# Matmul cost estimate in the build-time scheduler, and the transpose-bank rotation shared by the attention value product and head finish

A Trainium2 kernel in raw Bass, reviewed for correctness before it was run.

## The reference

~~~python
import jax, jax.numpy as jnp
from jax import lax
import numpy as np
import math
D_MODEL = 1024
BATCH = 1
SEQ = 2048
DEPTH = 1
D_MIX = D_MODEL
D_A = D_MIX // 4
D_B = D_MIX // 4
D_C = D_MIX // 2
A_HEADS = 4
A_HEAD_DIM = D_A // A_HEADS
SGU_CHUNK = 128
CONV_WIDTH = 31
C_HEADS = 4
C_HEAD_DIM = D_C // C_HEADS
HGRN_CHUNK = 64
LN_EPS = 1e-5
DEEPNORM_ALPHA = (2 * DEPTH) ** 0.25
DEEPNORM_BETA = (8 * DEPTH) ** -0.25
SPLIT_SIZES = (D_A, D_A, D_A, D_B, D_B, D_B, D_C, D_C, D_C, D_C)
D_IN = 3 * D_A + 3 * D_B + 4 * D_C
def _layernorm(x, g, b):
    xf = x.astype(jnp.float32)
    mu = jnp.mean(xf, axis=-1, keepdims=True)
    var = jnp.mean(jnp.square(xf - mu), axis=-1, keepdims=True)
    return ((xf - mu) * lax.rsqrt(var + LN_EPS)).astype(x.dtype) * g + b
def _sgu_mixer(u, v, ln_g, ln_b, w_s, b_s):
    u = jax.nn.gelu(u)
    v = _layernorm(jax.nn.gelu(v), ln_g, ln_b)
    bsz, seq, _ = v.shape
    n_chunks = seq // SGU_CHUNK
    vc = v.reshape(bsz, n_chunks, SGU_CHUNK, A_HEADS, A_HEAD_DIM)
    causal = jnp.tril(jnp.ones((SGU_CHUNK, SGU_CHUNK), dtype=bool))
    w = jnp.where(causal[None], w_s, 0)
    mixed = jnp.einsum('hts,bnshd->bnthd', w, vc) + b_s.T[None, None, :, :, None]
    return u * mixed.reshape(bsz, seq, D_A)
def _conv_module(val, glu_gate, w_dw, b_dw, ln_g, ln_b):
    h = val * jax.nn.sigmoid(glu_gate)
    h = lax.conv_general_dilated(
        h, w_dw[:, None, :], window_strides=(1,),
        padding=[(CONV_WIDTH - 1, 0)],
        dimension_numbers=('NWC', 'WIO', 'NWC'),
        feature_group_count=D_B) + b_dw
    h = _layernorm(h, ln_g, ln_b)
    return jax.nn.silu(h)
def _hgrn2_mixer(q, f_logit, i, lb, norm_g):
    bsz, seq, _ = q.shape
    out_dtype = q.dtype
    f = lb + (1.0 - lb) * jax.nn.sigmoid(f_logit.astype(jnp.float32))
    log_f = jnp.log(f)
    k = 1.0 - f
    qf = jax.nn.silu(q.astype(jnp.float32))
    vf = i.astype(jnp.float32)
    n_chunks = seq // HGRN_CHUNK
    def to_chunks(t):
        return t.reshape(bsz, n_chunks, HGRN_CHUNK, C_HEADS, C_HEAD_DIM).transpose(1, 0, 3, 2, 4)
    causal = jnp.tril(jnp.ones((HGRN_CHUNK, HGRN_CHUNK), dtype=bool))
    def step(state, inp):
        qc, kc, vc, gc = inp
        b = jnp.cumsum(gc, axis=2)
        diff = b[:, :, :, None, :] - b[:, :, None, :, :]
        decay = jnp.exp(jnp.where(causal[None, None, :, :, None], diff, -jnp.inf))
        scores = jnp.einsum('bhtd,bhsd,bhtsd->bhts', qc, kc, decay)
        o_intra = jnp.einsum('bhts,bhsv->bhtv', scores, vc)
        o_inter = jnp.einsum('bhtd,bhdv->bhtv', qc * jnp.exp(b), state)
        b_last = b[:, :, -1:, :]
        new_state = (jnp.exp(b_last[:, :, 0, :])[..., None] * state
                     + jnp.einsum('bhsd,bhsv->bhdv', kc * jnp.exp(b_last - b), vc))
        return new_state, o_intra + o_inter
    state0 = jnp.zeros((bsz, C_HEADS, C_HEAD_DIM, C_HEAD_DIM), jnp.float32)
    _, o = lax.scan(step, state0, (to_chunks(qf), to_chunks(k), to_chunks(vf), to_chunks(log_f)))
    o = o.transpose(1, 0, 3, 2, 4).reshape(bsz, seq, C_HEADS, C_HEAD_DIM)
    o = o * lax.rsqrt(jnp.mean(jnp.square(o), axis=-1, keepdims=True) + LN_EPS)
    return o.reshape(bsz, seq, D_C).astype(out_dtype) * norm_g
def _hybrid_layer(x, w_in, sgu_ln_g, sgu_ln_b, sgu_w, sgu_b, conv_w, conv_b,
                  conv_ln_g, conv_ln_b, lb, hgrn_norm_g, w_out, post_ln_g, post_ln_b):
    h = jnp.einsum('bsd,de->bse', x, w_in)
    offsets = np.cumsum(SPLIT_SIZES)[:-1].tolist()
    a_u, a_v, a_g, b_val, b_glu, b_g, c_q, c_f, c_i, c_g = jnp.split(h, offsets, axis=-1)
    y_a = _sgu_mixer(a_u, a_v, sgu_ln_g, sgu_ln_b, sgu_w, sgu_b) * jax.nn.silu(a_g)
    y_b = _conv_module(b_val, b_glu, conv_w, conv_b, conv_ln_g, conv_ln_b) * jax.nn.silu(b_g)
    y_c = _hgrn2_mixer(c_q, c_f, c_i, lb, hgrn_norm_g) * jax.nn.silu(c_g)
    y = jnp.concatenate([y_a, y_b, y_c], axis=-1)
    y = jnp.einsum('bse,ed->bsd', y, w_out)
    return _layernorm(DEEPNORM_ALPHA * x + y, post_ln_g, post_ln_b)
def first_inputs(seed: int = 0) -> dict:
    key = jax.random.key(seed)
    ks = jax.random.split(key, 16)
    f32 = jnp.float32
    nrm = lambda k, shape, s: jax.random.normal(k, shape, f32) * s
    x = jax.random.normal(ks[0], (BATCH, SEQ, D_MODEL), f32)
    w_in = nrm(ks[1], (DEPTH, D_MODEL, D_IN), D_MODEL ** -0.5)
    sgu_ln_g = 1.0 + nrm(ks[2], (DEPTH, D_A), 0.02)
    sgu_ln_b = nrm(ks[3], (DEPTH, D_A), 0.02)
    sgu_w = nrm(ks[4], (DEPTH, A_HEADS, SGU_CHUNK, SGU_CHUNK), 0.5 * SGU_CHUNK ** -0.5)
    sgu_b = 1.0 + nrm(ks[5], (DEPTH, A_HEADS, SGU_CHUNK), 0.02)
    conv_w = nrm(ks[6], (DEPTH, CONV_WIDTH, D_B), CONV_WIDTH ** -0.5)
    conv_b = nrm(ks[7], (DEPTH, D_B), 0.01)
    conv_ln_g = 1.0 + nrm(ks[8], (DEPTH, D_B), 0.02)
    conv_ln_b = nrm(ks[9], (DEPTH, D_B), 0.02)
    hgrn_lb = nrm(ks[10], (DEPTH, D_C), 0.1)
    hgrn_norm_g = 1.0 + nrm(ks[11], (DEPTH, D_C), 0.02)
    w_out = nrm(ks[12], (DEPTH, D_MIX, D_MODEL), DEEPNORM_BETA * D_MIX ** -0.5)
    post_ln_g = 1.0 + nrm(ks[13], (DEPTH, D_MODEL), 0.02)
    post_ln_b = nrm(ks[14], (DEPTH, D_MODEL), 0.02)
    return {"x": x, "w_in": w_in, "sgu_ln_g": sgu_ln_g, "sgu_ln_b": sgu_ln_b,
            "sgu_w": sgu_w, "sgu_b": sgu_b, "conv_w": conv_w, "conv_b": conv_b,
            "conv_ln_g": conv_ln_g, "conv_ln_b": conv_ln_b, "hgrn_lb": hgrn_lb,
            "hgrn_norm_g": hgrn_norm_g, "w_out": w_out, "post_ln_g": post_ln_g,
            "post_ln_b": post_ln_b}
def first_block(x, w_in, sgu_ln_g, sgu_ln_b, sgu_w, sgu_b, conv_w, conv_b, conv_ln_g,
              conv_ln_b, hgrn_lb, hgrn_norm_g, w_out, post_ln_g, post_ln_b):
    gamma = jax.nn.softmax(hgrn_lb.astype(jnp.float32), axis=0)
    lower_bounds = jnp.cumsum(gamma, axis=0) - gamma[0:1]
    for l in range(DEPTH):
        x = _hybrid_layer(x, w_in[l], sgu_ln_g[l], sgu_ln_b[l], sgu_w[l], sgu_b[l],
                          conv_w[l], conv_b[l], conv_ln_g[l], conv_ln_b[l],
                          lower_bounds[l], hgrn_norm_g[l], w_out[l], post_ln_g[l], post_ln_b[l])
    return x
_first_inputs = first_inputs
def first_inputs(seed=0):
    import zlib
    import numpy as np
    out = dict(_first_inputs(seed))
    spreads = {}
    factors = {'sgu_ln_g': 8.0,
     'sgu_ln_b': 8.0,
     'sgu_b': 8.0,
     'conv_b': 8.0,
     'conv_ln_g': 8.0,
     'conv_ln_b': 8.0,
     'hgrn_norm_g': 8.0,
     'post_ln_g': 2.743,
     'post_ln_b': 2.873}
    for name, (base, spread) in spreads.items():
        noise = np.random.default_rng([zlib.crc32(name.encode()), seed]).standard_normal(out[name].shape)
        drawn = base * np.exp(spread * noise) if base else spread * noise
        out[name] = __import__('jax').numpy.asarray(drawn.astype(out[name].dtype))
    for name, factor in factors.items():
        out[name] = (out[name] * factor).astype(out[name].dtype)
    return out
_narrow_inputs = first_inputs
def first_inputs(seed=0):
    out = dict(_narrow_inputs(seed))
    wider = {'sgu_ln_g': 12.0,
     'sgu_ln_b': 12.0,
     'sgu_b': 9.49,
     'conv_ln_g': 9.09,
     'conv_ln_b': 8.32,
     'hgrn_norm_g': 4.26,
     'post_ln_g': 3.09,
     'post_ln_b': 3.09}
    for name, times in wider.items():
        mean = out[name].mean()
        out[name] = (mean + times * (out[name] - mean)).astype(out[name].dtype)
    return out
D_MIX_2 = D_MODEL
POOL_WINDOWS = (2, 4, 8, 16)
N_POOL_GROUPS = len(POOL_WINDOWS)
POOL_WIDTH = D_MIX_2 // 4
POOL_GROUP = POOL_WIDTH // N_POOL_GROUPS
DIFF_WIDTH = D_MIX_2 // 2
DIFF_HEAD_DIM = 64
DIFF_HEADS = DIFF_WIDTH // (2 * DIFF_HEAD_DIM)
SB_WIDTH = D_MIX_2 - POOL_WIDTH - DIFF_WIDTH
SB_HEAD_DIM = 64
SB_HEADS = SB_WIDTH // SB_HEAD_DIM
D_IN_2 = POOL_WIDTH + 3 * DIFF_WIDTH + 3 * SB_WIDTH
D_FF = -(-(8 * D_MODEL) // (3 * 256)) * 256
Q_BLOCK = 128
EPS = 1e-6
def rmsnorm(x, g):
    x32 = x.astype(jnp.float32)
    y = x32 * lax.rsqrt(jnp.mean(x32 * x32, axis=-1, keepdims=True) + EPS)
    return y.astype(x.dtype) * g
def pool_mixer(u, pool_w, pool_scale):
    B_, S, _ = u.shape
    ug = u.reshape(B_, S, N_POOL_GROUPS, POOL_GROUP)
    cs = jnp.cumsum(ug.astype(jnp.float32), axis=1)
    cs = jnp.concatenate([jnp.zeros_like(cs[:, :1]), cs], axis=1)
    t = jnp.arange(S)[:, None]
    w = jnp.array(POOL_WINDOWS, dtype=jnp.int32)[None, :]
    lo = jnp.maximum(t + 1 - w, 0)
    cnt = jnp.minimum(t + 1, w).astype(jnp.float32)[..., None]
    gidx = jnp.arange(N_POOL_GROUPS)[None, :]
    win_sum = cs[:, 1:] - cs[:, lo, gidx]
    pooled = (win_sum / cnt - ug.astype(jnp.float32)).astype(u.dtype)
    mixed = jnp.einsum('bsgc,gcd->bsgd', pooled, pool_w)
    return mixed.reshape(B_, S, POOL_WIDTH) * pool_scale
def diff_attention(q, k, v, lam, lam_init, g):
    B_, S = q.shape[0], q.shape[1]
    scale = DIFF_HEAD_DIM ** -0.5
    outs = []
    for start in range(0, S, Q_BLOCK):
        end = start + Q_BLOCK
        qb, kb, vb = q[:, start:end], k[:, :end], v[:, :end]
        s = jnp.einsum('bqhrd,bkhrd->bhrqk', qb, kb).astype(jnp.float32) * scale
        mask = jnp.arange(end)[None, :] <= (start + jnp.arange(Q_BLOCK))[:, None]
        p = jax.nn.softmax(jnp.where(mask, s, -jnp.inf), axis=-1)
        attn = p[:, :, 0] - lam * p[:, :, 1]
        outs.append(jnp.einsum('bhqk,bkhe->bqhe', attn.astype(vb.dtype), vb))
    o = jnp.concatenate(outs, axis=1)
    o = rmsnorm(o, g) * (1.0 - lam_init)
    return o.reshape(B_, S, DIFF_WIDTH)
def stick_breaking_attention(q, k, v, g):
    B_, S = q.shape[0], q.shape[1]
    scale = SB_HEAD_DIM ** -0.5
    outs = []
    for start in range(0, S, Q_BLOCK):
        end = start + Q_BLOCK
        qb, kb, vb = q[:, start:end], k[:, :end], v[:, :end]
        z = jnp.einsum('bqhd,bkhd->bhqk', qb, kb).astype(jnp.float32) * scale
        mask = jnp.arange(end)[None, :] < (start + jnp.arange(Q_BLOCK))[:, None]
        log_1mb = jnp.where(mask, jax.nn.log_sigmoid(-z), 0.0)
        suffix = lax.cumsum(log_1mb, axis=3, reverse=True) - log_1mb
        a = jnp.where(mask, jnp.exp(jax.nn.log_sigmoid(z) + suffix), 0.0)
        outs.append(jnp.einsum('bhqk,bkhd->bqhd', a.astype(vb.dtype), vb))
    o = jnp.concatenate(outs, axis=1)
    return rmsnorm(o, g).reshape(B_, S, SB_WIDTH)
def second_inputs(seed: int = 0) -> dict:
    key = jax.random.key(seed)
    ks = jax.random.split(key, 18)
    f32 = jnp.float32
    nrm = lambda k, shape, s: (jax.random.normal(k, shape, f32) * s).astype(f32)
    return {
        "x": nrm(ks[0], (BATCH, SEQ, D_MODEL), 1.0),
        "norm1_g": 1.0 + nrm(ks[1], (DEPTH, D_MODEL), 0.02),
        "w_in": nrm(ks[2], (DEPTH, D_MODEL, D_IN_2), D_MODEL ** -0.5),
        "pool_w": nrm(ks[3], (DEPTH, N_POOL_GROUPS, POOL_GROUP, POOL_GROUP), POOL_GROUP ** -0.5),
        "pool_scale": 1.0 + nrm(ks[4], (DEPTH, POOL_WIDTH), 0.02),
        "lam_q1": nrm(ks[5], (DEPTH, DIFF_HEAD_DIM), 0.1),
        "lam_k1": nrm(ks[6], (DEPTH, DIFF_HEAD_DIM), 0.1),
        "lam_q2": nrm(ks[7], (DEPTH, DIFF_HEAD_DIM), 0.1),
        "lam_k2": nrm(ks[8], (DEPTH, DIFF_HEAD_DIM), 0.1),
        "diff_norm_g": 1.0 + nrm(ks[9], (DEPTH, 2 * DIFF_HEAD_DIM), 0.02),
        "sb_norm_g": 1.0 + nrm(ks[10], (DEPTH, SB_HEAD_DIM), 0.02),
        "w_out": nrm(ks[11], (DEPTH, D_MIX_2, D_MODEL), D_MIX_2 ** -0.5),
        "norm2_g": 1.0 + nrm(ks[12], (DEPTH, D_MODEL), 0.02),
        "w_gate": nrm(ks[13], (DEPTH, D_MODEL, D_FF), D_MODEL ** -0.5),
        "w_up": nrm(ks[14], (DEPTH, D_MODEL, D_FF), D_MODEL ** -0.5),
        "w_down": nrm(ks[15], (DEPTH, D_FF, D_MODEL), D_FF ** -0.5),
        "final_norm_g": 1.0 + nrm(ks[16], (D_MODEL,), 0.02),
    }
def second_block(x, norm1_g, w_in, pool_w, pool_scale, lam_q1, lam_k1, lam_q2, lam_k2,
              diff_norm_g, sb_norm_g, w_out, norm2_g, w_gate, w_up, w_down, final_norm_g):
    B_, S, _ = x.shape
    c0 = POOL_WIDTH
    c1 = c0 + 3 * DIFF_WIDTH
    for l in range(DEPTH):
        h = rmsnorm(x, norm1_g[l])
        p = jnp.einsum('bsd,de->bse', h, w_in[l])
        u = p[..., :c0]
        dq, dk, dv = jnp.split(p[..., c0:c1], 3, axis=-1)
        sq, sk, sv = jnp.split(p[..., c1:], 3, axis=-1)
        a_out = pool_mixer(u, pool_w[l], pool_scale[l])
        lam_init = 0.8 - 0.6 * math.exp(-0.3 * l)
        lam = (jnp.exp(jnp.sum(lam_q1[l] * lam_k1[l]).astype(jnp.float32))
               - jnp.exp(jnp.sum(lam_q2[l] * lam_k2[l]).astype(jnp.float32)) + lam_init)
        b_out = diff_attention(dq.reshape(B_, S, DIFF_HEADS, 2, DIFF_HEAD_DIM),
                               dk.reshape(B_, S, DIFF_HEADS, 2, DIFF_HEAD_DIM),
                               dv.reshape(B_, S, DIFF_HEADS, 2 * DIFF_HEAD_DIM),
                               lam, lam_init, diff_norm_g[l])
        c_out = stick_breaking_attention(sq.reshape(B_, S, SB_HEADS, SB_HEAD_DIM),
                                         sk.reshape(B_, S, SB_HEADS, SB_HEAD_DIM),
                                         sv.reshape(B_, S, SB_HEADS, SB_HEAD_DIM),
                                         sb_norm_g[l])
        mix = jnp.concatenate([a_out, b_out, c_out], axis=-1)
        x = x + jnp.einsum('bse,ed->bsd', mix, w_out[l])
        h2 = rmsnorm(x, norm2_g[l])
        gate = jnp.einsum('bsd,df->bsf', h2, w_gate[l])
        up = jnp.einsum('bsd,df->bsf', h2, w_up[l])
        x = x + jnp.einsum('bsf,fd->bsd', jax.nn.silu(gate) * up, w_down[l])
    return rmsnorm(x, final_norm_g)
_first_inputs_2 = second_inputs
def second_inputs(seed=0):
    import zlib
    import numpy as np
    out = dict(_first_inputs_2(seed))
    spreads = {}
    factors = {'pool_scale': 8.0,
     'lam_q1': 8.0,
     'lam_k2': 3.182,
     'diff_norm_g': 5.44,
     'sb_norm_g': 6.239,
     'norm2_g': 4.877,
     'final_norm_g': 2.86}
    for name, (base, spread) in spreads.items():
        noise = np.random.default_rng([zlib.crc32(name.encode()), seed]).standard_normal(out[name].shape)
        drawn = base * np.exp(spread * noise) if base else spread * noise
        out[name] = __import__('jax').numpy.asarray(drawn.astype(out[name].dtype))
    for name, factor in factors.items():
        out[name] = (out[name] * factor).astype(out[name].dtype)
    return out
_narrow_inputs_2 = second_inputs
def second_inputs(seed=0):
    out = dict(_narrow_inputs_2(seed))
    wider = {'pool_scale': 3.86,
     'lam_q1': 12.0,
     'diff_norm_g': 3.77,
     'sb_norm_g': 3.79,
     'final_norm_g': 3.22}
    for name, times in wider.items():
        mean = out[name].mean()
        out[name] = (mean + times * (out[name] - mean)).astype(out[name].dtype)
    return out
def setup_inputs(seed=0):
    out = dict(first_inputs(seed))
    for name, value in second_inputs(seed + 1).items():
        if name != "x":
            out[name + "_2"] = value
    return out
def reference(
    x, w_in, sgu_ln_g, sgu_ln_b, sgu_w, sgu_b, conv_w, conv_b, conv_ln_g, conv_ln_b, hgrn_lb,
    hgrn_norm_g, w_out, post_ln_g, post_ln_b, norm1_g_2, w_in_2, pool_w_2, pool_scale_2,
    lam_q1_2, lam_k1_2, lam_q2_2, lam_k2_2, diff_norm_g_2, sb_norm_g_2, w_out_2, norm2_g_2,
    w_gate_2, w_up_2, w_down_2, final_norm_g_2,
):
    x = first_block(
        x, w_in, sgu_ln_g, sgu_ln_b, sgu_w, sgu_b, conv_w, conv_b, conv_ln_g, conv_ln_b,
        hgrn_lb, hgrn_norm_g, w_out, post_ln_g, post_ln_b,
    )
    return second_block(
        x, norm1_g_2, w_in_2, pool_w_2, pool_scale_2, lam_q1_2, lam_k1_2, lam_q2_2, lam_k2_2,
        diff_norm_g_2, sb_norm_g_2, w_out_2, norm2_g_2, w_gate_2, w_up_2, w_down_2,
        final_norm_g_2,
    )
_drawn_inputs = setup_inputs
def setup_inputs(seed=0):
    import zlib
    import numpy as np
    out = dict(_drawn_inputs(seed))
    spreads = {}
    factors = {'lam_q2_2': 64.0, 'lam_k2_2': 64.0}
    for name, (base, spread) in spreads.items():
        noise = np.random.default_rng([zlib.crc32(name.encode()), seed]).standard_normal(out[name].shape)
        drawn = base * np.exp(spread * noise) if base else spread * noise
        out[name] = __import__('jax').numpy.asarray(drawn.astype(out[name].dtype))
    for name, factor in factors.items():
        out[name] = (out[name] * factor).astype(out[name].dtype)
    return out
~~~

## The kernel before

This version failed with a data race:

~~~text
RaceCondition: Single-core race (core 0)
WRITE(TP0) without proper synchronization with prior op READ(TP0) which is PE instruction #10224, but this WRITE is only synchronized with PE instructions through #10217.
Prior Instruction I-11656 :  PE Matmult wait:S[d_dv0]>=224 out=[dt.float32@bank6_set:[[512, 128], [1, 128]]] in=[dt.float32@DV_set:[[2048, 128], [1, 128]], dt.float32@TP0_set:[[512, 128], [1, 128]]] start_tensor_calc=True stop_tensor_calc=False tile_size=(128, 128) tile_position=(0, 0) 
Current Instruction I-30558 : ACT Activation wait:S[s_pe]>=962 out=[dt.float32@TP0_set:[[512, 128], [1, 512]]] in=[dt.float32@bank4_set:[[512, 128], [1, 512]], 0, 1, 0] func=ActivationFunctionType.Copy  update:S[s_act]++1
~~~

Parts that the change does not touch are left out, as marked.

~~~python
from contextlib import ExitStack
import concourse.bass as bass
import numpy as np
from concourse import mybir
F32 = mybir.dt.float32
F32R = mybir.dt.float32r
BF16 = mybir.dt.bfloat16
U8 = mybir.dt.uint8
ALU = mybir.AluOpType
ACT = mybir.ActivationFunctionType
AX = mybir.AxisListType
D = 1024
SUB = 512
NT = SUB // 128
KB = D // 128
DFF = 2816
NF = DFF // 128
ALPHA = 2.0 ** 0.25
LN_EPS = 1e-5
EPS = 1e-6
TAPS = 31
HALO = TAPS - 1
SCALE = 0.125
BIG = -1e30
LEVELS = (1, 2, 4, 8, 16, 32, 64)
PV = {}
# ... lines 27 to 32 left out
PV_N = _at
N_A, N_B, N_C, N_F = 28, 8, 20, 3 * NF
T_A, T_B, T_C, T_E, T_F = 0, 28, 36, 56, 64
N_TILES = 64 + N_F
# ... lines 37 to 47 left out
class Queue:
    dma_now = 0.0
    def __init__(self, sem):
        self.sem, self.items, self.now = sem, [], 0.0
    def do(self, fn, ns):
        self.now += ns
        s = Step(self, fn, self.now)
        self.items.append(s)
        return s
    def dma(self, out, in_, slot):
        self.now += 60
        Queue.dma_now = max(Queue.dma_now, self.now) + volume(out) / 250
        s = Step(self, lambda e: e.dma_start(out, in_), Queue.dma_now + 2000, slot)
        slot.last = s
        self.items.append(s)
        return s
    def wait(self, *steps):
        for s in steps:
            if s is not None:
                s.wanted = True
                self.now = max(self.now, s.end + 60)
                self.items.append((s,))
    def count(self):
# ... lines 71 to 75 left out
    def play(self, e):
        seen = {}
        for s in self.items:
# ... lines 79 to 88 left out
            else:
                s.fn(e)
def width(ap):
    return int(np.prod(ap.shape[1:]))
def volume(ap):
# ... lines 94 to 99 left out
class Weaver:
# ... lines 101 to 105 left out
    def step(self, lane):
# ... lines 107 to 114 left out
        else:
            lane.at = max([self.pe.now] + [s.end + 60 for s in y if s is not None])
    def ready(self):
        for ln in self.lanes:
            if ln.need is not None and ln.need in self.ev:
                ln.need = None
        return [ln for ln in self.lanes if ln.need is None]
    def sides(self, until=None):
        now = self.pe.now
        self.budget = min(self.budget + self.share * (now - self.last), 2500.0)
        while until is None or self.pe.now < until:
            r = [ln for ln in self.ready() if ln.at <= (self.pe.now if until is None else until)
                 and (ln.light or until is not None or self.budget > 0)]
            if not r:
                break
            t = self.pe.now
            ln = min(r, key=lambda ln: ln.at)
            if until is not None:
                self.pe.now = max(self.pe.now, ln.at)
            self.step(ln)
            self.budget -= self.pe.now - t
        self.last = self.pe.now
    def push(self):
        r = self.ready()
        assert r, ("nothing can go on", [ln.need for ln in self.lanes])
        ln = min(r, key=lambda ln: ln.at)
        self.pe.now = max(self.pe.now, ln.at)
        self.step(ln)
    def run(self, main):
        for y in main:
            if y is None:
                self.sides()
            elif isinstance(y, tuple):
                while y not in self.ev:
                    self.push()
            else:
                t = max([0.0] + [s.end for s in y if s is not None])
                if t > self.pe.now:
                    self.sides(t)
    def drain(self):
        while self.lanes:
            self.push()
class Region:
    def __init__(self, halves):
        self.halves = halves
        self.ready, self.free = [()] * 4, [()] * 4
    def pair(self, j, part):
        return self.halves[j // 2][:, j % 2, part, :, :].rearrange("p a n -> p (a n)")
    def block(self, k, part):
        j = k // 2
        return self.halves[j // 2][:, j % 2, part, k % 2, :]
def build(nc, x_t, x_n, wts, pv, rows, sgu_wt, sgu_bb, masks, pool_w, out, n_sub, dump=None):
    T = n_sub * SUB
    ctx = ExitStack()
    with ctx:
        def sem(name):
            return ctx.enter_context(nc.semaphore(name))
        pe, act, dve, pool, sp = (Queue(sem(n)) for n in ("s_pe", "s_act", "s_dve", "s_pool", "s_sp"))
        W = Weaver(pe)
        ev = W.ev
        slots = {}
        def slot(name):
            if name not in slots:
                slots[name] = Slot(sem("d_" + name))
            return slots[name]
        def load(name, out_ap, in_ap):
            s = slot(name)
            sp.wait(s.last)
            return sp.dma(out_ap, in_ap, s)
        def sb(name, shape, dt=F32, stack=ctx):
            return stack.enter_context(nc.sbuf_tensor(name, shape, dt))
        NRAW, NSLOT = 3, 4
        NW = NRAW - 1
        pvt = sb("pvt", [128, PV_N])
        ident_bf = sb("ident_bf", [128, 128], BF16)
        mask_bf = sb("mask_bf", [128, 2, 128], BF16)
        poolw = sb("poolw", [128, 2, 128])
        lamv = sb("lamv", [128, 8])
        small = sb("small", [128, 256])
        raw = [sb(f"raw{i}", [128, 1024]) for i in range(NRAW)]
        whi = [sb(f"whi{i}", [128, 1024], F32R) for i in range(NSLOT)]
        wlo = [sb(f"wlo{i}", [128, 1024], F32R) for i in range(NSLOT)]
        eps_t = sb("eps_t", [128, 2])
        lbt = sb("lbt", [128, 4, 4])
        lamp = sb("lamp", [128, 2, 64])
        ident = pvt[:, PV["ident"]]
        def place(*sets):
            size = [sum(-(-(int(np.prod(shape[1:])) * (1 if dt == U8 else 4)) // 32) * 32 for _, shape, dt in a)
                    for a in sets]
            got = {}
            largest = size.index(max(size))
            for a in sets[:largest] + sets[largest + 1:]:
                with ExitStack() as st:
                    for name, shape, dt in a:
                        got[name] = sb(name, shape, dt, st)
            for name, shape, dt in sets[largest]:
                got[name] = sb(name, shape, dt)
            return got
        def two(name, shape, dt=F32, n=2):
            return [(f"{name}{i}", shape, dt) for i in range(n)]
        m = place([("Ub", [128, 2, 16 + SUB], F32)], two("GS", [128, SUB]))
        Ub, GS = m["Ub"], [m["GS0"], m["GS1"]]
        m = place([("R", [128, NT, D], F32)],
                  two("QS", [128, SUB], F32, 4) + two("PT", [128, 16 + SUB]))
        R = m["R"]
        QS = [m[f"QS{i}"] for i in range(4)]
        PT = [m[f"PT{i}"] for i in range(2)]
        m = place([("Z0b", [128, 2, 2, 2, SUB], F32R)],
                  [("AH", [128, 2, 2, SUB], F32R), ("AL", [128, 2, 2, SUB], F32R)],
                  [("HN", [128, NT, D], F32)])
        AH, AL, HN = m["AH"], m["AL"], m["HN"]
        Z = [Region([sb("Z0a", [128, 2, 2, 2, SUB], F32R), m["Z0b"]]),
             Region([sb("Z1a", [128, 2, 2, 2, SUB], F32R), sb("Z1b", [128, 2, 2, 2, SUB], F32R)])]
        m = place([("sguw", [128, 4, 128], F32), ("sgub", [128, 2, 128], F32), ("sgug", [128, 2, 256], F32),
                   ("lmask", [128, 7, 128], U8)]
                  + [x for n in ("Fb", "Kb", "Qb", "Gb", "Sb", "Tb") for x in two(n, [128, SUB])]
                  + [("Ib", [128, NT, SUB], F32), ("St", [128, 4, 128], F32)] + two("SS", [128, 3, 128])
                  + [("Hc", [128, 2, HALO + SUB], F32), ("acc", [128, 2, SUB], F32), ("sg", [128, SUB], F32),
                     ("BG", [128, 2, SUB], F32), ("Vb", [128, NT, 256], F32), ("UG", [128, 2, SUB], F32),
                     ("uu", [128, SUB], F32), ("uc", [128, NT, 256], F32),
                     ("gb", [128, 2, D], F32)] + two("XS", [128, D]),
                  two("KS", [128, 2048], F32R, 3) + [("DQ", [128, 4, SUB], F32R),
                   ("P0", [128, 2048], F32), ("P1", [128, 2056], F32), ("P2", [128, 2048], F32)] + two("TP", [128, SUB])
                  + two("OR", [128, NT, 128]) + [("PY", [128, SUB], F32), ("PY2", [128, 128], F32), ("DV", [128, 16, 128], F32),
                   ("gf", [128, D], F32)]
                  + two("OS", [128, SUB]) + two("AF", [128, SUB]))
        sguw, sgub, sgug, lmask, Ib, St, Hc, acc, sg, BG, Vb, UG, uu, uc, gb = (
            m[n] for n in ("sguw", "sgub", "sgug", "lmask", "Ib", "St", "Hc", "acc", "sg", "BG", "Vb", "UG", "uu",
                           "uc", "gb"))
        uc2 = uu
        Fb, Kb, Qb, Gb, Sb, Tb, SS, XS, TP, OR, OS, AF = (
            [m[f"{n}{i}"] for i in range(2)] for n in ("Fb", "Kb", "Qb", "Gb", "Sb", "Tb", "SS", "XS", "TP", "OR",
                                                       "OS", "AF"))
        KS = [m[f"KS{i}"] for i in range(3)]
        P0, P1, P2, DQ, DV, PY, PY2, gf = (m[n] for n in ("P0", "P1", "P2", "DQ", "DV", "PY", "PY2", "gf"))
        bank = [ctx.enter_context(nc.psum_tensor(f"bank{i}", [128, 512], F32)) for i in range(8)]
        def dram(name, shape, dt=F32):
            return nc.dram_tensor(name, shape, dt, kind="Internal").ap()
        Yd = dram("Yd", [n_sub, 4, 128, 2, SUB])
        X1d = dram("X1d", [T, D])
        Y2d = dram("Y2d", [n_sub, 4, 128, 2, SUB])
        Kd = dram("Kd", [6, 2, 128, T])
        Qd = dram("Qd", [6, 64, 2, 2, T])
        Vd = dram("Vd", [6, 128, T // 128, 128])
        def mm(o, a, b, start, stop):
            n = width(b)
            ns = 0.42 * max(n, 512 if n < 256 else n) if b.dtype == F32R else 1.7 * n if b.dtype == F32 else 0.42 * n
            return pe.do(lambda e: e.matmul(o, a, b, start=start, stop=stop, skip_group_check=True), ns)
        def tr(o, a):
            return pe.do(lambda e: e.transpose(o, a, ident), 109)
        table = {"now": None}
        def actv(o, i, f, **kw):
            ns = 0.84 * width(i) + 190 + (91 if "accum_out" in kw else 0)
            if f not in (ACT.Copy, ACT.Square, ACT.Identity) and f != table["now"]:
                table["now"] = f
                ns += 1280
            return act.do(lambda e: e.activation(o, i, f, **kw), ns)
        def tt(o, a, b, op, q=None):
            q = q or dve
            return q.do(lambda e: e.tensor_tensor(o, a, b, op), 2.1 * width(o) + 60 if q is pool else 1.04 * width(o) + 70)
        def ts(o, a, s1, s2, op0, op1=None, **kw):
            ns = (1.04 if in_psum(a) or "accum_out" in kw else 0.8) * width(o) + 80
            if op1 is None:
                return dve.do(lambda e: e.tensor_scalar(o, a, s1, s2, op0, **kw), ns)
            return dve.do(lambda e: e.tensor_scalar(o, a, s1, s2, op0, op1, **kw), ns)
        def stt(o, a, s, b, op0, op1, **kw):
            return dve.do(lambda e: e.scalar_tensor_tensor(o, a, s, b, op0, op1, **kw), 1.04 * width(o) + 130)
        def pcol(name, j=0):
            return pvt[:, PV[name].start + j:PV[name].start + j + 1]
        def bc(ap, n, at=1):
            shape = list(ap.shape)
            return ap.unsqueeze(at).to_broadcast(shape[:at] + [n] + shape[at:])
        small_at = [0]
        def cols(n):
            if small_at[0] + n > 256:
                small_at[0] = 0
            a = small_at[0]
            small_at[0] += n
            return small[:, a:a + n]
        def rstd(out_ap, var_ap, scale, eps_ap, after):
            act.wait(*after)
            a = actv(out_ap, var_ap, ACT.Sqrt, scale=scale, bias=eps_ap)
            dve.wait(a)
            return dve.do(lambda e: e.reciprocal(out_ap, out_ap), 6.3 * width(out_ap) + 70)
        raw_free = [None] * NRAW
        def fetch(i, src, stored=()):
            sp.wait(raw_free[i], *stored)
            return load(f"raw{i}", raw[i][:, :], src)
        def split(i, d, hi, lo, free=(), q=None):
            act.wait(d, *free)
            a = actv(hi, raw[i][:, :], ACT.Copy)
            q = q or pool
            q.wait(a, d, *free)
            b = tt(lo, raw[i][:, :], hi.bitcast(F32), ALU.subtract, q)
            raw_free[i] = b
            return a, b
        order = []
        for s in range(n_sub + 1):
            if s < n_sub:
                order += list(range(T_A, T_A + N_A - 6))
            if s > 0:
                order += list(range(T_B, T_B + N_B))
            if s < n_sub:
                order += list(range(T_A + N_A - 6, T_A + N_A))
            if s > 0:
                order += list(range(T_C, T_C + N_C))
        for s in range(n_sub):
            order += list(range(T_E, N_TILES))
        w_made, w_taken, w_loaded = [0], [0], []
        w_ready, w_used = {}, {}
        def make(upto):
            while w_made[0] < min(upto, len(order)):
                j = w_made[0]
                used = w_used.get(j - NSLOT)
                assert j < NSLOT or used is not None
                while len(w_loaded) < min(j + NW, len(order)):
                    n = len(w_loaded)
                    w_loaded.append(fetch(n % NW, wts[order[n]]))
                w_ready[j] = split(j % NW, w_loaded[j], whi[j % NSLOT][:, :], wlo[j % NSLOT][:, :], (used,),
                                   dve if j < NSLOT else pool)
                w_made[0] += 1
        def take(n, expect):
            j = w_taken[0]
            assert order[j] == expect, (order[j], expect)
            make(j + n)
            w_taken[0] += n
            for i in range(n):
                pe.wait(*w_ready[j + i])
            return list(range(j, j + n))
        for j in range(4):
            d = fetch(NW, x_t[0, j])
            if j == 0:
                for n in range(NW):
                    w_loaded.append(fetch(n, wts[order[n]]))
            Z[1].ready[j] = split(NW, d, Z[1].pair(j, 0), Z[1].pair(j, 1), q=dve)
            if j == 0:
                make(2)
        make(NSLOT)
        c_pv = load("c_pv", pvt[:, :], pv)
        c_rows = load("c_rows", gb[:, :, :], rows[:, 0:2 * D].rearrange("p (a n) -> p a n", a=2))
        c_sgug = load("c_sgug", sgug[:, :, :], rows[:, 3 * D:3 * D + 512].rearrange("p (a n) -> p a n", a=2))
        c_sguw = load("c_sguw", sguw[:, :, :], sgu_wt)
        c_sgub = load("c_sgub", sgub[:, :, :], sgu_bb)
        mask_in = Ib[:, :, :].rearrange("p a n -> p (a n)")[:, 0:7 * 128].rearrange("p (a n) -> p a n", a=7)
        a = load("c_mask", mask_in, masks)
        act.wait(a)
        c_mask = actv(lmask[:, :, :], mask_in, ACT.Copy)
        pool.do(lambda e: e.memset(eps_t[:, 0:1], LN_EPS), 200)
        pool.do(lambda e: e.memset(eps_t[:, 1:2], EPS), 200)
        pool.do(lambda e: e.memset(St[:, :, :], 0.0), 200)
        pool.do(lambda e: e.memset(poolw[:, :, :], 0.0), 200)
        pool.do(lambda e: e.memset(Ub[:, :, 0:16], 0.0), 200)
        c_zero = pool.do(lambda e: e.memset(Hc[:, :, 0:HALO], 0.0), 200)
        ln_eps, rms_eps = eps_t[:, 0:1], eps_t[:, 1:2]
        sp.wait(c_zero)
        for g in range(4):
            c_poolw = sp.dma(poolw[64 * (g % 2):64 * (g % 2) + 64, g // 2, 64 * (g % 2):64 * (g % 2) + 64],
                             pool_w[g], slot("c_poolw"))
        pool.wait(c_sguw)
        c_tril = pool.do(lambda e: e.affine_select(
            sguw[:, :, :], sguw[:, :, :], [[0, 4], [1, 128]], ALU.is_ge, 0.0, base=0, channel_multiplier=-1), 600)
        act.wait(c_pv)
        actv(ident_bf[:, :], ident, ACT.Copy)
        actv(mask_bf[:, 0, :], pvt[:, PV["mask_diff"]], ACT.Copy)
        c_mask_bf = actv(mask_bf[:, 1, :], pvt[:, PV["mask_sb"]], ACT.Copy)
        lb_raw = pvt[:, PV["hgrn_lb"]]
        dve.wait(c_pv)
        a = tt(lbt[:, 0, :], lb_raw, lb_raw, ALU.subtract)
        act.wait(a)
        a = actv(lbt[:, 0, :], lbt[:, 0, :], ACT.Exp)
        dve.wait(a)
        a = dve.do(lambda e: e.reciprocal(lbt[:, 1, :], lbt[:, 0, :]), 100)
        dve.wait(a)
        a = tt(lbt[:, 1, :], lbt[:, 1, :], lbt[:, 0, :], ALU.mult)
        dve.wait(a)
        a = tt(lbt[:, 2, :], lbt[:, 1, :], lbt[:, 1, :], ALU.subtract)
        dve.wait(a)
        c_lb = ts(lbt[:, 3, :], lbt[:, 2, :], -1.0, 1.0, ALU.mult, ALU.add)
        lam_in = pvt[:, PV["lam"]].rearrange("p (a n) -> p a n", a=4)
        a = tt(lamp[:, :, :], lam_in[:, 0::2, :], lam_in[:, 1::2, :], ALU.mult)
        dve.wait(a)
        a = dve.do(lambda e: e.tensor_reduce(lamv[:, 0:2], lamp[:, :, :], AX.X, ALU.add), 200)
        act.wait(a)
        a = actv(lamv[:, 2:4], lamv[:, 0:2], ACT.Exp)
        dve.wait(a)
        a = tt(lamv[:, 4:5], lamv[:, 3:4], lamv[:, 2:3], ALU.subtract)
        dve.wait(a)
# ... lines 402 to 548 left out
        def hgrn(s, hp):
            S4 = [b[:, :].rearrange("p (c t) -> p c t", c=NT) for b in (bank[2], bank[3])]
            A = [bank[2], bank[3]]
            B = [bank[4], bank[5]]
# ... lines 553 to 925 left out
            W.add(pooling(s))
            for e_ in range(4):
                yield from fm_block(n[0], z, kq(kd, e_, "K"))
                yield from fm_block(n[0] + 1, z, kq(qd, e_, "Q"))
                n[0] += 2
            for e_ in (0, 2):
                yield from tm_pairs(n[0], z, vv(e_, True))
                n[0] += 2
            for e_ in (4, 5):
                yield from fm_block(n[0], z, kq(kd, e_, "K"))
                yield from fm_block(n[0] + 1, z, kq(qd, e_, "Q"))
                n[0] += 2
            yield from tm_pairs(n[0], z, vv(4, True))
            z.free = [(last_used(),)] * 4
            ev["C done", s] = True
            yield ("pool y", s)
            ev["R read",] = tuple(slot(x).last for x in ("qs0", "qs1", "qs2", "qs3", "qv0", "qv2")) + ev["pool y", s]
        def pooling(s):
            n = 16 + SUB
            for j in range(2):
                u, t0, t1 = Ub[:, j, :], PT[0], PT[1]
                dve.wait(ev["u", s, j], ev["src read",], ev.get(("pool mm",)), slot("y2p").last)
                steps = [(slice(0, 128), t0, u, 1)]
                if j == 0:
                    steps += [(slice(64, 128), t1, t0, 2)]
                else:
                    steps += [(slice(0, 128), t1, t0, 2), (slice(0, 128), t0, t1, 4), (slice(64, 128), t1, t0, 8)]
                for r, dst, src, w in steps:
                    lo = 2 * w - 1
                    x = tt(dst[r, lo:n], src[r, lo:n], src[r, lo - w:n - w], ALU.add)
                    dve.wait(x)
                for r, src in ((slice(0, 64), t0), (slice(64, 128), t1)):
                    at = 16
                    if s == 0:
                        ic = pvt[r, PV["inv_cnt"].start + 16 * j:PV["inv_cnt"].start + 16 * j + 16]
                        x = tt(t0[r, 16:32], src[r, 16:32], ic, ALU.mult)
                        dve.wait(x)
                        x = tt(t0[r, 16:32], t0[r, 16:32], u[r, 16:32], ALU.subtract)
                        at = 32
                    iw = pvt[r, PV["inv_w"].start + j:PV["inv_w"].start + j + 1]
                    x = stt(t0[r, at:n], src[r, at:n], iw, u[r, at:n], ALU.mult, ALU.subtract)
                yield [x, ev.get(("bank7",))]
                pe.wait(x, ev.get(("bank7",)), c_poolw)
                m = mm(bank[7][:, :], poolw[:, j, :], t0[:, 16:n], True, True)
                ev["pool mm",] = m
                act.wait(m, x, slot("y2p").last)
                a = actv(t1[:, 0:SUB], bank[7][:, :], ACT.Copy, scale=pcol("pool_scale", j))
                ev["bank7",] = a
                sp.wait(a)
                ev["Y2", s, j] = load("y2p", Y2d[s, 0, :, j, :], t1[:, 0:SUB])
                yield [a]
            pool.wait(x)
            ev["halo2", s] = pool.do(lambda e: e.tensor_copy(Ub[:, :, 0:16], Ub[:, :, SUB:SUB + 16]), 200)
            ev["pool read", s, 0] = ev["pool read", s, 1] = x
            ev["pool y", s] = (slot("y2p").last, m)
        nk, nsc, ntp, nor = [0], [0], [0], [0]
        k_free, sc_free, tp_free, TP_free = [()] * 3, [()] * 2, [()] * 2, [None] * 2
        live = {"P0": (), "P1": (), "P2": (), "DQ": [()] * NT, "DV": [()] * 4, "O": ()}
        or_free = [()] * 2
        def load_k(s, e_, half):
            i = nk[0] % 3
            nk[0] += 1
            n = SUB * (s + 1)
            sp.wait(*k_free[i], *[x for z in range(s + 1) for x in ev["K", z, e_]], slot(f"ks{i}").last)
            for part in range(2):
                d = sp.dma(KS[i][64 * part:64 * part + 64, 0:n].bitcast(F32), Kd[e_, part, 64 * half:64 * half + 64, 0:n],
                           slot(f"ks{i}"))
            return i, d
        def load_q(s, e_, qt):
            sp.wait(*live["DQ"][qt], *ev["Q", s, e_], slot(f"dq{qt}").last)
            at = SUB * s + 128 * qt
            for rep in range(2):
                d = sp.dma(DQ[64 * rep:64 * rep + 64, :, 128 * qt:128 * qt + 128].bitcast(F32),
                           Qd[e_, :, :, :, at:at + 128].rearrange("p h a t -> p (h a) t"), slot(f"dq{qt}"))
            return d
        def load_v(s, e_, g):
            sp.wait(*live["DV"][g], *[x for z in range(s + 1) for x in ev["V", z, e_]], slot(f"dv{g}").last)
            return sp.dma(DV[:, 4 * g:4 * g + 4, :], Vd[e_, :, 4 * g:4 * g + 4, :], slot(f"dv{g}"))
        def chunks(n):
            w = [512] * (n // 512)
            if n % 512 == 128 and w:
                w[-1:] = [384, 256]
            elif n % 512:
                w.append(n % 512)
            return w
        def scores(i, half, qt, n, which, ready, use):
            at = 0
            q = slice(128 * qt, 128 * qt + 128)
            ws = chunks(n)
            for c, w in enumerate(ws):
                b = 2 + nsc[0] % 2
                nsc[0] += 1
                yield list(sc_free[b - 2]) + list(ready if c == 0 else ())
                pe.wait(*sc_free[b - 2], *(ready if c == 0 else ()))
                o = bank[b][:, 0:w]
                mm(o, DQ[:, 2 * half, q], KS[i][:, at:at + w], True, False)
                if c == len(ws) - 1:
                    mm(bank[b][:, w - 128:w], ident_bf[:, :], mask_bf[:, which, :], False, False)
                m = mm(o, DQ[:, 2 * half + 1, q], KS[i][:, at:at + w], False, True)
                sc_free[b - 2] = use(o, at, w, c, m)
                at += w
            ev["score",] = m
        def apply_v(src, base, n, v_ap, o_ap, ready, v_ready, after_group):
            nb = n // 128
            groups = [list(range(a, min(a + 4, nb))) for a in range(0, nb, 4)]
            pend = None
            def av(gi, x, evd):
                g = groups[gi]
                last = gi == len(groups) - 1
                yield [evd, v_ready[gi]]
                pe.wait(evd, v_ready[gi])
                if gi == 0:
                    pe.wait(*live["O"])
                for k, t in enumerate(g):
                    m = mm(o_ap, TP[x][:, 128 * k:128 * k + 128], v_ap(t), gi + k == 0, last and k == len(g) - 1)
                TP_free[x] = m
                ev["av",] = m
                after_group(gi, m)
            for gi, g in enumerate(groups):
                x = ntp[0] % 2
                ntp[0] += 1
                yield list(tp_free[x]) + list(ready if gi == 0 else ())
                pe.wait(*tp_free[x], *(ready if gi == 0 else ()))
                for k, t in enumerate(g):
                    m = tr(bank[4 + x][:, 128 * k:128 * k + 128], src[:, base + 128 * t:base + 128 * t + 128])
                w = 128 * len(g)
                act.wait(m, TP_free[x])
                a = actv(TP[x][:, 0:w], bank[4 + x][:, 0:w], ACT.Copy)
                tp_free[x] = (a,)
                ev["tr",] = m
                if pend:
                    yield from av(*pend)
                pend = (gi, x, a)
            yield from av(*pend)
        def finish(s, e_, x, fac_ready, fac, width, gain):
            dve.wait(*fac_ready)
            o4 = OR[x][:, :, :].rearrange("p c (a n) -> p (c a) n", n=width)
            y = tt(o4, o4, bc(fac, width, 2), ALU.mult)
            yield [y]
            i = ntp[0] % 2
            ntp[0] += 1
            pe.wait(y, *tp_free[i])
            for c in range(NT):
                m = tr(bank[4 + i][:, 128 * c:128 * c + 128], OR[x][:, c, :])
            or_free[x] = (m,)
            act.wait(m, slot("py").last, c_dg)
            a = actv(PY[:, :], bank[4 + i][:, :], ACT.Copy, scale=gain)
            tp_free[i] = (a,)
            sp.wait(a)
            ev["Y2", s, 2 + e_] = load("py", Y2d[s, (2 + e_) // 2, :, e_ % 2, :], PY[:, :])
        def diff_front(P, pn, qt, n, k, qd, which, l0):
            mn, ls, mb = cols(8), cols(4), cols(2)
            B = (P, P1)
            names = (pn, "P1")
            for r in range(2):
                got = []
                def use(o, at, w, c, m, r=r, got=got):
                    dve.wait(m, *live[names[r]])
                    y = ts(B[r][:, at:at + w], o, -SCALE, None, ALU.mult, ALU.min,
                           accum_out=mn[:, 4 * r + c:4 * r + c + 1])
                    got.append(y)
                    return (y,)
                ki, kd = k(r)
                yield from scores(ki, r, qt, n, 0, (kd, qd), use)
                which(r)
                dve.wait(got[-1])
                y = dve.do(lambda e, r=r, nc_=len(got): e.tensor_reduce(
                    mb[:, r:r + 1], mn[:, 4 * r:4 * r + nc_], AX.X, ALU.min), 80)
                act.wait(y, *got)
                lap = l0 if r == 0 else ls[:, 0:1]
                e_ = actv(B[r][:, 0:n], B[r][:, 0:n], ACT.Exp, scale=-1.0, bias=mb[:, r:r + 1], accum_out=lap)
                yield [y]
            yield [e_]
            dve.wait(e_)
            y = dve.do(lambda e: e.reciprocal(ls[:, 1:2], ls[:, 0:1]), 80)
            dve.wait(y, c_lam)
            y = stt(ls[:, 2:3], ls[:, 1:2], l0, lamv[:, 5:6], ALU.mult, ALU.mult)
            dve.wait(y)
            y = stt(P[:, 0:n], P1[:, 0:n], ls[:, 2:3], P[:, 0:n], ALU.mult, ALU.add)
            live["P1"] = (y,)
            return y
        def stick_front(P, pn, qt, n, half, k, qd, which):
            base = 2048 - n
            got = []
            def use(o, at, w, c, m):
                act.wait(m, *live[pn], *live["P1"])
                actv(P[:, base + at:base + at + w], o, ACT.Sigmoid, scale=SCALE)
                a = actv(P1[:, base + at:base + at + w], o, ACT.Sigmoid, scale=-SCALE)
                got.append(a)
                return (a,)
            ki, kd = k(half)
            yield from scores(ki, half, qt, n, 1, (kd, qd), use)
            which(half)
            yield [got[-1]]
            dve.wait(got[-1], c_one)
            rev = P1[:, 2047:base - 1:-1] if base else P1[:, 2047::-1]
            y = dve.do(lambda e: e.tensor_tensor_scan(rev, rev, rev, 1.0, ALU.mult, ALU.min), 1.04 * n + 70)
            dve.wait(y)
            y = tt(P[:, base:2048], P[:, base:2048], P1[:, base + 1:2049], ALU.mult)
            live["P1"] = (y,)
            return y
        c_one = None
        def attention():
            units = []
            for s in range(n_sub):
                for e_ in range(6):
                    for half in range(1 if e_ < 4 else 2):
                        units += [(s, e_, half, qt) for qt in range(NT)]
            heads = [(s, e_) for s in range(n_sub) for e_ in range(6)]
            kq_of, v_of, rec = {}, {}, {}
            def known(s, e_, names):
                return all((n, z, e_) in ev for n in names for z in range(s + 1))
            def get(i, what):
                if i < len(heads) and (i, what) not in kq_of and known(*heads[i], "KQ"):
                    kq_of[i, what] = (load_q(*heads[i], what[1]) if what[0] == "q" else load_k(*heads[i], what[1]))
            def get_v(i, g):
                if i < len(heads) and (i, g) not in v_of and known(*heads[i], "V") and g <= heads[i][0]:
                    v_of[i, g] = load_v(*heads[i], g)
            def front():
                nonlocal c_one
                z = n_sub - 1
                for k in (("y stored", z, 1), ("conv y stored", z), ("sgu y stored", z)):
                    yield k
                over = (ev["y stored", z, 1] + ev["conv y stored", z] + ev["sgu y stored", z] + (ev["halo", z],)
                        + tuple(ev["hgrn banks",]) + (ev["bank6",], ev["bank7",]))
                for k in ("P0", "P1", "P2", "O"):
                    live[k] = over
                live["DQ"] = [over] * NT
                live["DV"] = [over] * 4
                for i in range(3):
                    k_free[i] = over
                for i in range(2):
                    sc_free[i] = tp_free[i] = over
                pool.wait(*over)
                c_one = pool.do(lambda e: e.memset(P1[:, 2048:2049], 1.0), 200)
                ev["att",] = True
                for u, (s, e_, half, qt) in enumerate(units):
                    i = heads.index((s, e_))
                    if (half, qt) == (0, 0):
                        if e_ == 0:
                            for k in range(6):
                                for n in "KQ":
                                    yield (n, s, k)
                        for w in ("k", 0), ("q", 0), ("q", 1), ("q", 2), ("q", 3), ("k", 1):
                            get(i, w)
                        get(i + 1, ("k", 0))
                        l0 = cols(NT)
                    if u > 1:
                        yield ("back", u - 2)
                    pn = ("P0", "P2")[u % 2]
                    P = (P0, P2)[u % 2]
                    n = SUB * s + 128 * (qt + 1)
                    def done_with(r):
                        m = (ev["score",],)
                        if qt == NT - 1:
                            k_free[kq_of[i, ("k", r)][0]] = m
                            if r == 0:
                                get(i + 1, ("k", 1))
                        if r == 1:
                            live["DQ"][qt] = m
                            get(i + 1, ("q", qt))
                    k = lambda r: kq_of[i, ("k", r)]
                    if e_ < 4:
                        y = yield from diff_front(P, pn, qt, n, k, kq_of[i, ("q", qt)], done_with, l0[:, qt:qt + 1])
                    else:
                        y = yield from stick_front(P, pn, qt, n, half, k, kq_of[i, ("q", qt)], done_with)
                    rec[u] = (P, pn, n, y, l0)
                    ev["front", u] = True
            def back():
                yield ("att",)
                for u, (s, e_, half, qt) in enumerate(units):
                    i = heads.index((s, e_))
                    if (half, qt) == (0, 0):
                        if e_ == 0:
                            for k in range(6):
                                yield ("V", s, k)
                        if (s, e_) == (2, 0):
                            yield ("norms done",)
                            for g in (2, 3):
                                live["DV"][g] = ev["norms done",]
                        for g in range(s + 1):
# ... lines 1207 to 1512 left out
def kernel(**inputs):
# ... lines 1514 to 1520 left out
    for name, a in ins.items():
        arrays[f"in_{name}_dram"] = a
        args.append(nc.dram_tensor(f"in_{name}_dram", a.shape, _mybir.dt.from_np(a.dtype), kind="ExternalInput").ap())
    n, d = ins["x_n"].shape
    out = nc.dram_tensor("out_0_dram", (n, d), _mybir.dt.float32, kind="ExternalOutput").ap()
# ... lines 1526 to 1529 left out
~~~

## The change

The build weaves several generator lanes into one PE stream using estimated step times. `mm` now estimates a matmul from both its moving width and its stationary width, with a small fixed cost, so that the weave follows the machine more closely. `finish` normalises a head's output, transposes it through bank 4 or 5 and stores it. It now borrows whichever bank the rotation counter points at and leaves the counter to `apply_v`, so the value product's groups alternate strictly over `TP0`/`TP1` and banks 4/5.

~~~diff
--- before.py
+++ after.py
@@ -256,10 +256,10 @@
         Kd = dram("Kd", [6, 2, 128, T])
         Qd = dram("Qd", [6, 64, 2, 2, T])
         Vd = dram("Vd", [6, 128, T // 128, 128])
         def mm(o, a, b, start, stop):
-            n = width(b)
-            ns = 0.42 * max(n, 512 if n < 256 else n) if b.dtype == F32R else 1.7 * n if b.dtype == F32 else 0.42 * n
+            n, w = width(b), width(a)
+            ns = 0.42 * (max(n, 2 * w) if b.dtype == F32R else 4 * max(n, w) if b.dtype == F32 else n) + 2
             return pe.do(lambda e: e.matmul(o, a, b, start=start, stop=stop, skip_group_check=True), ns)
         def tr(o, a):
             return pe.do(lambda e: e.transpose(o, a, ident), 109)
         table = {"now": None}
@@ -1062,9 +1062,8 @@
             o4 = OR[x][:, :, :].rearrange("p c (a n) -> p (c a) n", n=width)
             y = tt(o4, o4, bc(fac, width, 2), ALU.mult)
             yield [y]
             i = ntp[0] % 2
-            ntp[0] += 1
             pe.wait(y, *tp_free[i])
             for c in range(NT):
                 m = tr(bank[4 + i][:, 128 * c:128 * c + 128], OR[x][:, c, :])
             or_free[x] = (m,)
~~~

## The check

The check is the build for the chip, then a run in the instruction-level simulator with its race detector on. The run must end, and the outputs must be finite and agree with the reference within bounds. The ways it can end:

A. it passes
B. a data race: two accesses to the same memory (SBUF, PSUM or DRAM) that nothing orders, a PSUM bank conflict among them
C. a semaphore race: a wait that different increments can meet, or an increment or clear that is not ordered with a wait and can change what the wait sees
D. deadlock or hang: instructions wait on each other for ever, whether the build finds the cycle, the simulator stops, or the run times out
E. NaN or inf turns up in an output or on the way
F. wrong values: finite, but they differ from the reference by more than the check allows
G. a read of memory that was never written or still holds another tile's data, or an access out of bounds
H. the build refuses the kernel: no space, an operand or instruction that the hardware rules do not allow, or a check of the builder such as low-precision accumulation
I. the chip stops the program with an error

## The review, before the run

**The reported race.** The read is a `start=True` matmul of `TP0` with `DV` into bank 6, so it is the first matmul of group 0 of some unit. The write is a 512-wide ACT copy from bank 4 into `TP0`, synchronised only through PE #10217, while the read is PE #10224.

`apply_v` delays each product by one group: it transposes and copies group gi, then runs `yield from av(*pend)` for gi-1. `TP_free[x] = m` is set only inside `av`. When group gi copies into `TP[x]`, `TP_free[x]` covers group gi-2, which is right only if neighbouring groups have different x.

The old `finish` also advanced `ntp`. If it ran at a yield between two groups, group 0 took x=0, `finish` took 1, and group 1 took x=0 again. The copy then waited on an older `TP_free[0]` and hit the operand of the pending product. That matches the message.

**After the change, TP0/TP1.** Among the visible code only `apply_v` advances `ntp`, and only the back lane appears to run it. Groups run 0,1,0,1 within a unit and across units. The final `yield from av(*pend)` flushes before the next call, so `TP_free[x]` always names the last reader. Safe.

**Banks 4 and 5 with finish borrowing.**
- `finish` reads `i = ntp[0] % 2` after its only yield. It then runs wait, four transposes, the ACT copy and `tp_free[i] = (a,)` with no further yield.
- `apply_v` chooses x before its yield but evaluates `pe.wait(*tp_free[x], ...)` after it. From there to `tp_free[x] = (a,)` it does not yield.
- If `finish` lands in that yield, it uses 1-x. If it lands inside `av`, it uses the next group's bank, and the next group waits for its ACT copy.
- `finish` never touches `TP`, so sharing a bank index does no harm there.
- Each PE write of a bank therefore follows the last ACT read. The Trainium skill's PSUM page requires engines to be kept apart per bank and quadrant; these waits do that.

**PY and OR.** `act.wait(m, slot("py").last, c_dg)` orders the `PY` rewrite after its last store. `or_free[x] = (m,)` still names the last transpose. Unchanged and safe.

**The cost formula.** `width(a)` works on any sliced operand. A 128-wide stationary with n=512 in F32R costs as before plus 2 ns; F32 128 by 128 stays near 217 ns; F32R n=128 falls from 215 to about 108 ns. The matmul that `mm` emits does not change; the order in which lanes interleave does.

**Deadlock.** Every wait names a step already created, so trace order is a valid execution order. The `push` assertion depends on events, not on times. Low risk.

**Scores and shapes.** In the attention, banks 2/3 are used only by the front lane, with `sc_free` re-read after the yield. `chunks` gives at most 4 pieces up to n=2048 (1664 gives 512, 512, 384, 256), so the 8 `mn` columns suffice. `P1[:, 2048:2049]` is outside every later write.

**Least trust.** The new estimates reorder the whole weave, and `cols` is a 256-column ring with no wait on reuse. A diff unit takes 14 columns, and `l0` lives for about six units: 6*14 plus a few `l0` sets is near 100. The back lane and the norms add some, but this still looks under 256.

The omitted end of the kernel, including the use of `PY2` and the MLP, cannot be checked. `d_dv0>=224` is the fourteenth load of that slot, so the previous run stopped around head (2,1). Later heads and most MLP passes were not proven by it. Another separate lane that advances `ntp` there would bring the same race back.

**Numerics.** No arithmetic changes.

Chances: A 66%, B 18%, C 2%, D 3%, E 2%, F 5%, G 2%, H 1%, I 1%.

Forecast: A

## The result

The version passed the check.

## Why

**What the earlier run decides.** The racing read is a matmul with `start_tensor_calc=True`. In `apply_v` that flag is `gi + k == 0`, so it is the first product of group 0 of some unit. The racing write is a 512-wide copy from bank 4 into `TP0`, so it belongs to a full group with x = 0.

Every such copy waits `act.wait(m, TP_free[x])`, where `m` is the group's own last transpose. The write is synchronised with PE only through #10217, and the read is #10224. The writing group's transposes therefore lie before the read in PE order.

In `apply_v` the only copy emitted between group 0's copy and `yield from av(*pend)` for group 0 is that of group 1. Groups 0 and 1 therefore both had x = 0. `TP_free[0]` still named an older product, because `TP_free[x] = m` is set only inside `av`.

Two equal indices in a row need an odd number of other increments of `ntp`. The old `finish` had one, directly after `yield [y]`. How `finish` is run beside `apply_v` stands in lines left out, so that step is inferred.

**TP0 and TP1 now.** With the line gone from `finish`, `ntp` moves only in `apply_v` among the lines shown. Neighbouring groups differ in x. When group gi copies into `TP[x]`, the last reader was group gi-2, whose `av` has run, or a group of an earlier unit flushed by the final `yield from av(*pend)`. `TP_free[x]` names that group's last matmul. The Trainium skill's page "TensorE: Matmul & The Clock Gate" says matmuls complete in program order, so this one wait covers the whole group. If the lines left out run `apply_v` in one lane and do not advance `ntp`, this holds for any interleaving and does not depend on the estimates.

**Banks 4 and 5.** `finish` now shares a bank index with `apply_v`. It takes `i` after its only yield and reaches `tp_free[i] = (a,)` without another. `apply_v` evaluates `pe.wait(*tp_free[x], ...)` again after its own yield and also reaches `tp_free[x] = (a,)` without another. So neither can enter between the other's transposes and copy, and each PE write waits for the last ACT read.

A small slip would break this. If `finish` captured `tp_free[i]` before `yield [y]`, a group of `apply_v` could use that bank meanwhile, and the transposes could overwrite it before ACT had read it. A yield placed in `finish` between its transposes and its copy would open a like gap, since the next group of `apply_v` could take the same bank.

**The estimate.** `mm` still emits the same matmul. The new `ns` moves only the build's idea of time, hence the order in which lanes are woven. Wrong estimates can cost speed or uncover a missing wait, but they cannot alter a value by themselves.

**Not settled.** The two edits were tested together. A run with only one of them was not run, so the pass does not by itself say which removed the report. The new weave alone might have avoided that particular meeting of `finish` and `apply_v`. The code argues for the removed increment as the cause. The pass covers the one interleaving the build produced; the reuse of `cols`, which has no wait of its own, is covered only that far.

## On a chip

The weave is fixed at build time, so a chip gets the same instruction streams and waits, but the simulator's arithmetic need not be the chip's. The Trainium skill's page "ScalarE: Activation LUTs" gives measured errors, over inputs in [1, 2), of up to 165 ULP for exp and 58 for sqrt, and both functions are used here. Nothing shown compares the two, and a chip run was not run.

## The review in hindsight

The forecast was right. The deciding step was to read the race report against `apply_v`: group 0 pending, the counter moved by `finish`, group 1 landing on the same x, and a wait on an old `TP_free`. It then asked whether the shared bank index opened a new hole, and closed that by locating the yields.

It could have drawn more from the message. Because the write waits for its own transposes and is ordered only through #10217, its group's transposes must precede the read at #10224. That turns "matches the message" into a deduction about which groups met.

One number is slightly off. For F32R with n = 128 and a 128-wide stationary operand the new estimate is 0.42 * 256 + 2, about 109.5 ns, not "about 108". This has no effect on the result.

The place it trusted least, `cols` under a new weave, was a fair choice: that ring relies on distance and has no wait. Its count was left rough, and the pass shows only that the check found no overrun in this weave.

## What to carry to other kernels

When a rotating index selects both a buffer and the record of its last reader, check every place that advances the index, above all code that can run while a group is still pending. Where a user that needs only one of the rotated resources borrows the current index without advancing it, check that the wait is read and the new record stored with no yield between. After a change to cost estimates that reorder a schedule, look for protections that hold by distance and not by a wait. If a fix and a reorder are tested together, the run alone does not tell which removed the fault.
